# A change to a kernel

A Trainium2 kernel in raw Bass. Each change is traced through the code before it is run; then its result is given, and at the end why.

## The inputs

From the reference program:

~~~python
D_MODEL = 1024
BATCH = 1
SEQ = 512
DEPTH = 1
HEAD_DIM = 64
N_BRANCHES = 4
BRANCH_WIDTH = D_MODEL // 4
A_HEADS = BRANCH_WIDTH // HEAD_DIM
A_PATTERNS = ((128, 1), (512, 4), (2048, 16))
A_BLOCK = 128
B_HEADS = BRANCH_WIDTH // HEAD_DIM
B_LATENT = D_MODEL // 16
IDX_HEADS = 8
IDX_DIM = 32
TOPK_MAX = 256
TOPK_DIV = 4
Q_BLOCK = 128
C_HEADS = 4
C_KEY_DIM = 32
C_VAL_DIM = BRANCH_WIDTH // C_HEADS
C_GATE_RANK = 16
C_GATE_TAU = 16.0
C_CHUNK = 64
D_HEADS = 4
D_HEAD_SIZE = BRANCH_WIDTH // D_HEADS
D_DECAY_RANK = 16
D_ICLR_RANK = 16
D_GATE_RANK = 32
D_GN_EPS = 64e-5
D_IN_WIDTH = 3 * BRANCH_WIDTH + D_DECAY_RANK + D_ICLR_RANK + D_GATE_RANK
RPB_BUCKETS = 32
RPB_MAX_DIST = 2048
RPB_HEADS = A_HEADS + B_HEADS
MOE_GROUPS = 4
MOE_PER_GROUP = 8
MOE_EXPERTS = MOE_GROUPS * MOE_PER_GROUP
MOE_TOPK = 2
MOE_HIDDEN = 256
DN_ALPHA = (2 * DEPTH) ** 0.25
DN_BETA = (8 * DEPTH) ** -0.25
LN_EPS = 1e-5
IN_WIDTH = sum(w for _, w in IN_SPLITS)
DEPTH_2 = 2
GRID_W = 64
def setup_inputs(seed=0):
    out = dict(first_inputs(seed))
    for name, value in second_inputs(seed + 1).items():
        if name != "x":
            out[name + "_2"] = value
    return out
def setup_inputs(seed=0):
    import zlib
    import numpy as np
    out = dict(_drawn_inputs(seed))
    spreads = {}
    factors = {'b_kv_gain': 3.473,
     'c_norm_gain': 3.212,
     'd_w2': 3.517,
     'd_a0': 3.596,
     'd_k_k': 8.0,
     'd_k_a': 3.297,
     'd_gn_w': 4.162,
     'd_gn_b': 8.0,
     'router_g_bias': 6.278,
     'router_e_bias': 6.493,
     'norm_mem_g_2': 8.0,
     'ret_norm_g_2': 6.73,
     'pool_scale_2': 4.256,
     'na_q_norm_g_2': 8.0,
     'na_k_norm_g_2': 8.0,
     'na_rpb_2': 56.615,
     'mem_q_norm_g_2': 8.0,
     'mem_k_norm_g_2': 8.0,
     'norm_ffn_g_2': 2.965}
    for name, (base, spread) in spreads.items():
        noise = np.random.default_rng([zlib.crc32(name.encode()), seed]).standard_normal(out[name].shape)
        drawn = base * np.exp(spread * noise) if base else spread * noise
        out[name] = __import__('jax').numpy.asarray(drawn.astype(out[name].dtype))
    for name, factor in factors.items():
        out[name] = (out[name] * factor).astype(out[name].dtype)
    return out
~~~

## The kernel

This version passes the check below. Parts that the changes do not touch are left out, as marked.

~~~python
import math
from contextlib import ExitStack, contextmanager
import numpy as np
import concourse.bass as bass
from concourse import mybir
F32 = mybir.dt.float32
F32R = mybir.dt.float32r
ALU = mybir.AluOpType
ACT = mybir.ActivationFunctionType
AX = mybir.AxisListType
SEQ, D, FF, LAYERS, EXPERTS = 512, 1024, 2816, 2, 32
KT = D // 128
# ... lines 13 to 21 left out
FIRST_CHUNKS = 37
MOE_CHUNKS = 3
LAYER_CHUNKS = 66
# ... lines 25 to 28 left out
OVERFLOW = 2 * (-(-(2 * SEQ // (ROWS + 1)) // 2))
# ... lines 30 to 34 left out
RING = 17
# ... lines 36 to 40 left out
EARLY_CHUNKS = len(EARLY) // 2
# ... lines 42 to 48 left out
KEPT = CONST["up_same"]
# ... lines 50 to 59 left out
NA_TABLE = 60
class Kernel:
    def __init__(self, nc, dram):
        self.nc, self.dram, self.tensors = nc, dram, 0
        self.cleared_before, self.stages, self.together = ExitStack(), 0, None
class Order:
    def __init__(self, engine, sem):
        self.engine, self.sem, self.n = engine, sem, 0
# ... lines 68 to 71 left out
class Stream:
    def __init__(self, nc, ctx, dram):
        self.dram = dram
# ... lines 75 to 78 left out
        self.rounded = ctx.enter_context(nc.semaphore("w_rounded"))
        self.split = ctx.enter_context(nc.semaphore("w_split"))
        self.used = ctx.enter_context(nc.semaphore("w_used"))
        self.blocks = 0
# ... lines 83 to 97 left out
    def load(self, sp, upto=None):
# ... lines 99 to 123 left out
    def subtract(self, engine, upto=None):
# ... lines 125 to 146 left out
    def product(self, pe, out, moving, start, stop):
        hi, lo = self.take(pe)
        self.released(pe.matmul(out, hi, moving[0], start=start, stop=False))
        pe.matmul(out, hi, moving[1], start=False, stop=False)
        return pe.matmul(out, lo, moving[0], start=False, stop=stop)
# ... lines 152 to 160 left out
    with memory(k, w_hi=("r", SLOTS, CHUNK), w_lo=("r", SLOTS, CHUNK)) as (k.ws.hi, k.ws.lo):
        yield
@contextmanager
def halves_of_activations(k):
    with memory(k, xh=("r", KT, SEQ), xl=("r", KT, SEQ)) as (k.xh, k.xl):
        yield
class EarlyGates:
    def __init__(self, k, nc, ctx, first_chunk, tiles, banks, out):
# ... lines 169 to 173 left out
        self.rounded = ctx.enter_context(nc.semaphore("gate_rounded"))
        self.split = ctx.enter_context(nc.semaphore("gate_split"))
        self.blocks = self.n_copied = self.n_stored = self.n_rounded = self.n_split = 0
# ... lines 177 to 185 left out
    def prepare(self, act):
        for j in range(self.n_rounded, min(self.tiles, self.n_copied + 2)):
            act.wait_ge(self.loaded[j // 2 % 2], 16 * (j // 4 + 1))
            if j >= 2:
                act.wait_ge(self.made, j - 1)
            act.activation(self.hi[:, j % 2, :], self.part(j), ACT.Copy).then_inc(self.rounded, 1)
            self.n_rounded = j + 1
# ... lines 193 to 215 left out
        end = self.n_copied + n
# ... lines 217 to 232 left out
    def end(self, sp):
        assert self.n_stored == self.tiles
        for s in self.stored:
            sp.wait_ge(s, 8 * self.tiles)
# ... lines 237 to 244 left out
        with together(k, drained=drained), stage(k, *names) as out:
# ... lines 246 to 253 left out
def together(k, drained=False):
    nc = k.nc
    held, sems = ExitStack(), []
    with nc.Block(no_gpsimd_drain=not drained) as block:
        k.together = (block, held, sems)
        yield
        k.together = None
    k.cleared_before.close()
    k.cleared_before = held
    engines = (nc.sync, nc.scalar, nc.vector, nc.tensor, nc.gpsimd)
    for n, s in enumerate(sems):
        engines[n % len(engines)].sem_clear(s)
@contextmanager
def memory(k, **shapes):
    with ExitStack() as ctx:
        out = []
        for name, shape in shapes.items():
            dt = F32
            if shape[0] in ("r", "i"):
                dt, shape = (F32R if shape[0] == "r" else mybir.dt.int32), shape[1:]
            k.tensors += 1
            out.append(ctx.enter_context(k.nc.sbuf_tensor(f"{name}_{k.tensors}", [128, *shape], dt)))
        yield out[0] if len(out) == 1 else out
# ... lines 277 to 284 left out
        k.ws.load(sp, upto=1)
        k.ws.n_loaded = 1
# ... lines 287 to 329 left out
        k.ws.n_split = 1
    return names, dict(sync=sync, scalar=scalar, gpsimd=gpsimd, tensor=tensor, vector=vector)
def project(k, tiles, out, token_major, moving=None, n_moving=SEQ, first=None, aside=None, memory_aside=None,
            order=None, selection=None):
    ws = k.ws
# ... lines 335 to 435 left out
    with memory(k, nrm=((13 if mean else 4), n)) as b:
        yield b[:, 0:2, :], b[:, 0:3, :], b[:, 3, :], b[:, 4, :] if mean else None, b[:, 5:13, :] if mean else None
def norm_programs(k, src, gain, bias, eps, mean, buffers, hi=None, lo=None, out=None, n=SEQ, loads=()):
    ones = const(k, "ones")
    sq, y, rstd, mu, cent = buffers
# ... lines 441 to 471 left out
        act.activation(rstd, rstd, ACT.Exp, scale=-0.5).then_inc(rstd_ready, 1)
# ... lines 473 to 511 left out
    return names, dict(sync=sync, tensor_start=tensor_start, tensor=tensor, scalar=scalar, vector=vector)
def halve_programs(k, gain, wait_tile):
    names = ("tile_rounded", "tile_done")
    def scalar(act, t, tile_rounded, tile_done):
        wait_tile(act, t)
        act.activation(k.xh[:, t, :], k.res[:, t, :], ACT.Identity, scale=gain(t)).then_inc(tile_rounded, 1)
    def vector(dve, t, tile_rounded, tile_done):
        dve.wait_ge(tile_rounded, t + 1)
        dve.scalar_tensor_tensor(k.xl[:, t, :], k.res[:, t, :], gain(t), k.xh[:, t, :].bitcast(F32), ALU.mult,
                                 ALU.subtract).then_inc(tile_done, 1)
    return names, dict(scalar=scalar, vector=vector)
# ... lines 523 to 532 left out
    ws = k.ws
    late = [u for u in range(4 * KT) if u not in early]
    with memory(k, yh=("r", KT, SEQ), yl=("r", KT, SEQ), mh=("r", KT, SEQ), ml=("r", KT, SEQ), sig=(2, SEQ),
                part=(2, SEQ), ahead=(4, SEQ)) as (yh, yl, mh, ml, sig, part, ahead):
# ... lines 537 to 540 left out
        product_names, product = product_programs(k, KT, mh, ml, scale_residual,
                                                  [(len(late) + i) % 4 for i in range(2)])
# ... lines 543 to 680 left out
    ws = k.ws
    bank = [k.bank[b] for b in banks]
# ... lines 683 to 704 left out
    return names, dict(tensor=tensor, vector=vector)
# ... lines 706 to 720 left out
        act.activation(k.rstd, k.rstd, ACT.Exp, scale=-0.5).then_inc(rstd_ready, 1)
# ... lines 722 to 728 left out
    return names, dict(tensor=tensor, scalar=scalar, scalar_end=scalar_end, vector=vector)
# ... lines 730 to 741 left out
    with memory(k, att_p=(6, SEQ), att_s=(6, 4)) as (prob, small), \
# ... lines 743 to 892 left out
                    step(dve.tensor_tensor(y, y, kept["work"][:, p, :], ALU.mult))
# ... lines 894 to 911 left out
                            step(dve.tensor_tensor(p, b, u["bias"], ALU.add))
                            terms = p, u["select"]
                        dve.tensor_tensor_reduce(p, *terms, -u["scale"], LARGEST, ALU.add, ALU.min,
                                                 small[:, i % 6, 0:1]).then_inc(biased, 1)
# ... lines 916 to 946 left out
    return names, dict(loads=loads, loads_end=loads_end, scalar=scalar, tensor=tensor, vector=vector)
# ... lines 948 to 968 left out
        act.activation(total, total, ACT.Exp, scale=-0.5).then_inc(mem_rstd_ready, 1)
# ... lines 970 to 990 left out
    return names, dict(loads=loads, loads_end=loads_end, scalar=scalar, tensor=tensor, tensor_end=tensor_end,
                       vector=vector, vector_end=vector_end)
# ... lines 993 to 995 left out
    with memory(k, hn_sq=(2, SEQ), hn_r=(len(jobs), SEQ)) as (sq, r), \
# ... lines 997 to 1056 left out
    squares, rstd = ckv_work[:, 0, :], ckv_work[:, 1, :]
# ... lines 1058 to 1165 left out
    return names, dict(loads=loads, scalar=scalar, tensor=tensor, vector=vector)
# ... lines 1167 to 1178 left out
        return act.activation(tmp, tmp, ACT.Exp, scale=-1.0)
    def log(act):
        return act.activation(tmp, tmp, ACT.Ln, bias=k.eps[:, 3:4])
# ... lines 1182 to 1185 left out
        last = chunked(cum)[:, :, 63:64].to_broadcast([128, 8, 64])
# ... lines 1187 to 1189 left out
        act.activation(ki, cum, ACT.Exp, scale=-1.0)
# ... lines 1191 to 1197 left out
    return dict(tensor=tensor, absolute=absolute, least=least, exponent=exponent, log=log, sum=total, left=left,
                up_to=up_to, rest=rest, scale=scale)
def mixers_ab(k, pj, av, bias_dram, select, kvt, decays):
    yb = k.yb
    kvt = kvt.rearrange("p (t n) -> p t n", n=128)
    with memory(k, strips=(4, STRIP), moved=(SEQ,)) as (strips, moved):
# ... lines 1204 to 1219 left out
        for i, head in [(i, 2 * pair + half) for pair in range(4) for i in range(4) for half in range(2)]:
# ... lines 1221 to 1230 left out
            units.append(dict(q=q, keys=keys, n=n, scale=0.125, strip=head, values=values, pair=2 * b + h // 2,
                              bias=strips[:, head % 4, 384 - 128 * i:384 - 128 * i + n],
# ... lines 1233 to 1257 left out
    with memory(k, e_tmp=(SEQ,), kut=(4, 128), att=(4, 4, 128), st=(8, 256)) as (tmp, kut, att, st):
# ... lines 1259 to 1329 left out
def mixer_d(k, pj, av, cv, scratch):
# ... lines 1331 to 1345 left out
    with memory(k, tl=(SEQ,), zs=(2, 4)) as (tl, zs):
# ... lines 1347 to 1479 left out
    return dict(y=[k.yb[:, 6, :], k.yb[:, 7, :]], bonus=bonus, gate=ga, weight=lambda p: p1("gn_w", p),
                bias=lambda p: p1("gn_b", p), eps=k.eps[:, 2:3])
def delta_chunks(k, at, bt, kt, rt, vt, btt, ktt, zs, free):
    SETS, LAG = 15, 3
# ... lines 1484 to 1495 left out
    before = lambda c, n: SETS * (c // 2) + n
    taken_before = lambda c, n: len(on_vector) * (c // 2) + sum(m < n for m in on_vector)
    copied_before = lambda c, n: len(on_scalar) * (c // 2) + sum(m < n for m in on_scalar)
    with memory(k, d_own=(9, SEQ), d_r=(2, 256), d_u=(2, 256), d_z=(2, 64)) as (own, rr_all, uu_all, z), \
# ... lines 1500 to 1704 left out
def moe(k, gain1, bias1, gain2, bias2):
    ws = k.ws
    c0 = FIRST_CHUNKS - EARLY_CHUNKS
    expert0 = FIRST_CHUNKS
    assert ws.n_loaded == c0 and ws.n_split == c0 and ws.blocks == 16 * c0
    ws.skipped, ws.limit = EARLY_CHUNKS + EXPERTS * MOE_CHUNKS + LAYERS * MEM_CHUNKS, None
    ws.plan(0)
    ws.to_load = c0 + SLOTS
    ident, ones, up, numbers = const(k, "ident"), const(k, "ones"), const(k, "up"), const(k, "count")
# ... lines 1714 to 1716 left out
    with memory(k, ring=(RING - RELOADED - 4, CHUNK), work=(13 * SEQ,), xt=(3, KT * 128), xtm=(4, D),
# ... lines 1718 to 1763 left out
        squares = [work[:, D * n:D * n + D].rearrange("p (t n) -> p t n", n=128) for n in (2, 3)]
# ... lines 1765 to 1774 left out
        mem_out = [slots[n[1] % RING][:, 0:2 * SEQ] for n in mem_numbers]
        keys_bank, values_bank = (k.bank[6], k.bank[7]), (k.bank[3], k.bank[1])
        logit_rows = nrm[0:36, 6, :]
        halves = [slice(0, SEQ), slice(SEQ, 2 * SEQ)]
        tile = lambda t: slice(128 * t, 128 * t + 128)
# ... lines 1780 to 1785 stand in the diff
                engine.wait_ge(over_in[PASS_CHUNKS * (n % 2) + 2 * part + side], 16 * (n // 2 + 1))
            else:
                own = number(b, part, side)
                loads = sum(PASS_ORDER[c // PASS_CHUNKS][0] == "base" for c in range(own % RING, own + 1, RING))
                engine.wait_ge(chunk_in[own % RING], 16 * loads)
        def wait_used(engine, c):
            b, part = c // PASS_CHUNKS, c % PASS_CHUNKS // 2
            if part < 2:
                engine.wait_ge(g_used, 2 * b + part + 1)
            else:
                engine.wait_ge(y_ready, 2 * b + 2)
        def wait_released(engine, b, part, side):
            if number(b, part, side) >= RING:
                wait_used(engine, number(b, part, side) - RING)
        @block.sync
        def _(sp):
# ... lines 1802 to 1836 left out
            ws.to_load = c0 + SLOTS + 1
            ws.load(sp)
            sp.dma_start(k.par2[:, :], k.dram["params2"][0, :, :]).then_inc(params_in, 16)
# ... lines 1840 to 1846 stand in the diff
            weight_rows = ws.dram.rearrange("c p n -> (c p) n")
# ... lines 1848 to 1892 left out
        def _(pe):
# ... lines 1894 to 1980 left out
            def memory_keys(i, p):
# ... lines 1982 to 1985 left out
                if p:
                    last.then_inc(mem_ready, 1)
            def memory_values(i, q):
# ... lines 1989 to 1992 left out
                if q:
                    last.then_inc(mem_ready, 1)
# ... lines 1995 to 1999 left out
                memory_values(0, q)
# ... lines 2001 to 2013 stand in the diff
                    pe.wait_ge(y_low, PASSES)
                    pe.wait_ge(y_high, PASSES)
                if q == 1:
                    pe.wait_ge(mem_copied, 2)
                if q == 3:
                    pe.wait_ge(mem_copied, 3)
                for t in range(KT):
                    last = pe.transpose(k.bank[2 * q + t // 4][:, tile(t % 4)], xtm[:, q, tile(t)], ident)
# ... lines 2022 to 2033 stand in the diff
                act.wait_ge(rows_turned, n + 1)
                act.activation(xtm[:, n // 2, halves[n % 2]], k.bank[2 + n % 2][:, :], ACT.Copy).then_inc(rows_out, 1)
            def rows_low(b):
# ... lines 2037 to 2039 left out
                act.activation(xt[:, b % 3, halves[0]], k.bank[2][:, :], ACT.Copy).then_inc(x_low, 1)
            def y_out_low(b):
# ... lines 2042 to 2044 left out
                act.activation(y_rows[b % 2][:, 0:SEQ], k.bank[4][:, :], ACT.Copy).then_inc(y_low, 1)
# ... lines 2046 to 2048 left out
            act.activation(logit_rows, k.bank[4][0:36, :], ACT.Identity, bias=route_bias).then_inc(logits_copied, 1)
# ... lines 2050 to 2057 left out
            for u, c in enumerate(grid_order):
# ... lines 2059 to 2061 left out
                act.dma_start(k.grid_dram[:, SEQ * c:SEQ * c + SEQ], grid_rows[u][0:n_grid, :]).then_inc(grid_stored, 16)
# ... lines 2063 to 2073 left out
            def rows_to_features(q):
                act.wait_ge(back_turned, 2 * q + 1)
                for t in range(4):
# ... lines 2077 to 2098 stand in the diff
                act.wait_ge(rstd_done, 4 * q + 1)
                act.activation(rstd, rstd, ACT.Exp, scale=-0.5).then_inc(rstd_done, 1)
                act.wait_ge(rstd_done, 4 * q + 2)
                act.activation(shift, mean, ACT.Copy, scale=rstd).then_inc(rstd_done, 1)
                act.wait_ge(rstd_done, 4 * q + 3)
                act.activation(shift, shift, ACT.Copy, scale=-1.0).then_inc(rstd_done, 1)
                act.wait_ge(rstd_done, 4 * q + 4)
# ... lines 2106 to 2117 stand in the diff
            step = Order(dve, order)
            bc = lambda ap, n: ap.to_broadcast([128, 4, n])
# ... lines 2120 to 2213 left out
            blocks = numbers[:, 0:OVERFLOW].rearrange("p (b e) -> p b e", e=1).to_broadcast([128, OVERFLOW, 32])
# ... lines 2215 to 2245 left out
            def rows_to_features(q):
# ... lines 2247 to 2250 left out
                last.then_inc(res_ready2, 1)
            for q in range(4):
# ... lines 2253 to 2256 left out
                for half in range(2):
                    step(dve.bn_stats(stats[:, q, 6 * half:6 * half + 6], xtm[:, q, halves[half]]))
                dve.bn_aggr(moments[:, q, 0:2], stats[:, q, :]).then_inc(summed_y, 1)
# ... lines 2260 to 2266 stand in the diff
    assert ws.blocks == 16 * chunk0 and ws.to_split == chunk0 + 10
    heads = [(pj[:, T2[n] + p, :], par(g)) for n, g in (("nq", "naq"), ("nk", "nak"), ("mq", "memq")) for p in range(2)]
    heads.append((mk[:, :, :].rearrange("p a n -> p (a n)"), par("memk")))
    eighth = (0, 1, 4, 5)
    first_turn, last_turn = T2["rq"], T2["rq"] + 3
    tables = k.dram["tables"]
    at = 2 * SEQ + 2 * STRIP
    sq, r = k.yb[:, 0:2, :], k.yb[:, 2:4, :]
    cos, sin, turned = (k.yb[:, j, :] for j in (4, 5, 6))
    rotate, blk = const(k, "rotate"), const(k, "blk64")
# ... lines 2277 to 2286 stand in the diff
                   "pool_ready", "pool_product", "pool_scaled", "rows_ready", "rows_copied", "factors_turned",
                   "grid_in", "vector_order", *half_names) as (
                block, mats_in, mem_in, tables_in, strips_in, share_in,
                product_ready, product_copied, head_squared, head_summed, head_log, head_rstd, head_done,
                rotated, rotated_read, abs_ready, exp_ready, gamma_ready, powers_ready, decays_ready,
                pool_ready, pool_product, pool_scaled, rows_ready, rows_copied, factors_turned, grid_in, order,
# ... lines 2293 to 2300 stand in the diff
                    tables_in, 16)
                sp.dma_start(k.mats2[:, :], k.dram["mats2"][i, :, :]).then_inc(mats_in, 16)
                sp.dma_start(work[:, 0:2 * STRIP], tables[:, 2 * SEQ:at]).then_inc(strips_in, 16)
# ... lines 2304 to 2312 stand in the diff
            def _(pe):
                def head_sum(t):
# ... lines 2315 to 2319 left out
                def rotation(t):
                    pe.wait_ge(product_copied, t + 1)
# ... lines 2322 to 2325 left out
                for j in range(T2_TILES):
                    if j >= 4:
# ... lines 2328 to 2340 stand in the diff
                                                const(k, "ident"))
# ... lines 2342 to 2350 left out
                for m in range(2):
                    if m:
                        pe.wait_ge(product_copied, T2_TILES)
                    else:
                        pe.wait_ge(rotated_read, 4)
                    for t in range(KT):
# ... lines 2357 to 2363 left out
                        still = [(k.xh[:, t, 128 * q:128 * q + 128], k.xl[:, t, 128 * q:128 * q + 128]) for q in range(4)]
                        last = ws.product_tm(pe, [k.bank[4 - 4 * m + q][:, 0:256] for q in range(4)], still, 2, t == 0,
                                             t == KT - 1)
# ... lines 2367 to 2379 stand in the diff
                        if j >= 2:
# ... lines 2381 to 2383 left out
                        act.activation(sq[:, j % 2, :], heads[j][0], ACT.Square).then_inc(head_squared, 1)
                    if j == 0:
                        act.wait_ge(abs_ready, 1)
                        act.activation(lgam[:, 1, :], lgam[:, 1, :], ACT.Exp, scale=-1.0).then_inc(exp_ready, 1)
                        act.wait_ge(exp_ready, 1)
                        act.activation(lgam[:, 1, :], lgam[:, 1, :], ACT.Ln, bias=k.eps[:, 3:4]).then_inc(gamma_ready, 1)
                    if 1 <= j <= len(heads):
# ... lines 2391 to 2394 left out
                        if t in eighth:
                            act.activation(r[:, t % 2, :], k.bank[4 + t % 2][:, :], ACT.Ln, scale=1.0,
                                           bias=k.eps[:, 5:6]).then_inc(head_log, 1)
                        else:
                            act.activation(r[:, t % 2, :], k.bank[4 + t % 2][:, :], ACT.Ln, scale=1.0 / 64,
                                           bias=eps).then_inc(head_log, 1)
# ... lines 2401 to 2412 left out
            def _(dve):
# ... lines 2414 to 2437 left out
                def pool_sums(p):
# ... lines 2439 to 2446 left out
                    if p == 0:
# ... lines 2448 to 2461 stand in the diff
                        step(dve.tensor_scalar(lgam[:, 2, :], g, 0.0, None, ALU.min))
                    if j == 1:
                        dve.wait_ge(gamma_ready, 1)
                        step(dve.tensor_tensor(lgam[:, 2, :], lgam[:, 2, :], lgam[:, 1, :], ALU.subtract))
# ... lines 2466 to 2492 left out
    return dict(decays_ready=decays_ready, pool_scaled=pool_scaled, rows_copied=rows_copied, grid_in=grid_in)
# ... lines 2494 to 2497 left out
def retention(k, pj, rv, decays, prepared):
    with memory(k, wsc=(2, 4, SEQ)) as wsc:
        with stage(k, "scores_ready", "scores_used", "out_ready", "out_copied", "silu_done") as (
# ... lines 2501 to 2509 left out
            def _(pe):
                for t in range(10):
                    if t < 8:
                        p, j = divmod(t, 4)
                        if t == 0:
                            pe.wait_ge(prepared["pool_scaled"], 2)
                        if t >= 2:
                            pe.wait_ge(scores_used, 2 * t - 2)
                        for half in range(2):
                            rows = slice(64 * half, 64 * half + 64)
                            pe.matmul(score_bank(2 * t + half)[:, :], pj[rows, T2["rk"] + p, 128 * j:128 * j + 128],
                                      pj[rows, T2["rq"] + p, :], start=True, stop=True).then_inc(scores_ready, 1)
                    if t >= 2:
                        p, j = divmod(t - 2, 4)
                        if t == 2:
                            pe.wait_ge(prepared["rows_copied"], 2)
                        pe.wait_ge(scores_used, 2 * (t - 2) + 2)
                        for half in range(2):
                            rows = slice(64 * half, 64 * half + 64)
                            h = 2 * p + half
                            last = pe.matmul(out_bank(h)[rows, :], rv[:, j, 64 * h:64 * h + 64],
                                             wsc[:, half, j, :], start=j == 0, stop=j == 3)
                        last.then_inc(out_ready, 1)
            @block.vector
            def _(dve):
                dve.wait_ge(prepared["decays_ready"], 4)
                for u in range(16):
                    t, half = divmod(u, 2)
                    p, j = divmod(t, 4)
                    h = 2 * p + half
# ... lines 2540 to 2545 left out
                for p in range(2):
                    dve.wait_ge(out_ready, 4 * p + 4)
                    for half in range(2):
                        rows = slice(64 * half, 64 * half + 64)
                        dve.tensor_copy(k.yb[rows, p, :], out_bank(2 * p + half)[rows, :]).then_inc(out_copied, 1)
    return out_copied
def grid_bias_loads(bias, grid_dram, i):
    out = []
    for half in range(2):
        for h in range(4):
# ... lines 2556 to 2562 stand in the diff
            pj, rv, nv, mk, mv):
# ... lines 2564 to 2570 stand in the diff
                for q, h in order:
                    rows = slice(64 * (h % 2), 64 * (h % 2) + 64)
                    cols = slice(128 * q, 128 * q + 128)
                    b = bias[:, h, 7 - 2 * q:15 - 2 * q, :].rearrange("p r c -> p (r c)")
                    units.append(dict(q=pj[rows, T2["nq"] + h // 2, cols], keys=pj[rows, T2["nk"] + h // 2, :],
                                      n=SEQ, scale=1.0, bias=b, select=None, strip=None, rows=rows, cols=cols,
                                      values=[nv[:, j, 64 * h:64 * h + 64] for j in range(4)], pair=h // 2))
                for q, h in order:
                    rows = slice(64 * (h % 2), 64 * (h % 2) + 64)
                    cols = slice(128 * q, 128 * q + 128)
                    units.append(dict(q=pj[rows, T2["mq"] + h // 2, cols], keys=mk[rows, h // 2, :], n=256,
                                      scale=1.0, bias=None, select=None, strip=None, rows=rows, cols=cols,
                                      values=[mv[:, j, 64 * h:64 * h + 64] for j in range(2)], pair=2 + h // 2))
                attention(k, units, [k.yb[:, 4 + p, :] for p in range(4)],
                          work[:, :].rearrange("p (a n) -> p a n", n=SEQ), first_score_bank=4,
# ... lines 2586 to 2604 stand in the diff
    units = 4 * KT
    ffn_bank = lambda j, m: k.bank[4 + 2 * (j % 2) + m]
    with memory(k, ha=("r", nf, SEQ), hb=("r", nf, SEQ)) as (fh, fl):
        yh, yl, mh, ml = fh[:, 0:KT, :], fh[:, KT:2 * KT, :], fl[:, 0:KT, :], fl[:, KT:2 * KT, :]
        sig, part, silu = k.yb[:, 0:3, :], k.yb[:, 3:5, :], k.yb[:, 5:7, :]
# ... lines 2610 to 2623 left out
        root_names, root = root_programs(k, eps, part, k.bank[2])
# ... lines 2625 to 2628 left out
        with stage(k, "gate_ready", "gate_scaled", "sigmoid_ready", "branch_ready", "banks_free", "branch_rounded",
# ... lines 2630 to 2636 left out
            out_sems, root_sems, down_sems, end_sems, tile_sems, next_sems = (
                sems[e - n:e] for e, n in zip(ends, cuts))
            out_added, down_added = out_sems[2], down_sems[2]
            log_ready, rstd_ready = root_sems[3], root_sems[4]
            halves = halve_programs(k, gain, lambda engine, t: engine.wait_ge(out_added, t + 1))[1]
# ... lines 2642 to 2735 left out
            def _(dve):
# ... lines 2737 to 2769 left out
                for j in range(nf):
                    dve.wait_ge(act_ready, j + 1)
                    dve.tensor_tensor(silu[:, j % 2, :], ffn_bank(j, 0)[:, :], k.rstd, ALU.mult).then_inc(act_scaled, 1)
# ... lines 2773 to 2778 left out
                if out is None:
                    dve.wait_ge(params_in, 16)
                for dt in range(KT):
                    down["vector"](dve, dt, *down_sems)
                    if out is None:
                        end_root["vector"](dve, dt, *end_sems)
                        next_halves["vector"](dve, dt, *next_sems)
    def sum_squares(pe):
        pe.wait_ge(log_ready, 1)
# ... lines 2788 to 2794 stand in the diff
    with stage(k) as (block,):
        @block.sync
        def _(sp):
            for c in (end + 1, end + 2):
                sp.wait_ge(ws.loaded[c % SLOTS], 16 * (c // SLOTS + 1))
def build(nc, dram):
    with ExitStack() as ctx:
        k = Kernel(nc, dram)
        ctx.callback(lambda: k.cleared_before.close())
        k.bank = [ctx.enter_context(nc.psum_tensor(f"bank{b}", [128, 512], F32)) for b in range(8)]
        k.ws = Stream(nc, ctx, dram["weights"])
        k.gathered = [ctx.enter_context(nc.semaphore(f"gathered{n}")) for n in range(3)]
        k.over_in = [ctx.enter_context(nc.semaphore(f"over_in{n}")) for n in range(2 * PASS_CHUNKS)]
        k.scattered = [ctx.enter_context(nc.semaphore(f"scattered{n}")) for n in range(2)]
        k.res, k.consts, k.par1, k.par2, k.mats1, k.mats2, k.eps = ctx.enter_context(memory(
            k, res=(KT, SEQ), consts=(KEPT,), par1=(P1_COLS,), par2=(P2_COLS,), mats1=(512,), mats2=(256,), eps=(6,)))
# ... lines 2811 to 2814 left out
        k.grid_dram = nc.dram_tensor("grid_bias", (LAYERS * NA_TABLE, 4096), F32, kind="Internal").ap()
# ... lines 2816 to 2821 left out
        k.ws.limit = PROJECT_CHUNKS
        k.rstd = k.mats1[:, 0:SEQ]
        with halves_of_activations(k), memory(k, yb=(KT, SEQ), first_consts=(CONSTS - KEPT,)) as (k.yb, k.first_consts):
# ... lines 2825 to 2850 left out
            gate_sems.close()
        with memory(k, before_halves=(RELOADED, CHUNK)) as k.before_halves:
# ... lines 2853 to 2864 stand in the diff
    return w.reshape(k // 128, 128, f // 128, 128).transpose(2, 0, 1, 3).reshape(-1, 128, 128)
# ... lines 2866 to 2882 left out
def weight_stream(v):
# ... lines 2884 to 2906 left out
    for l in range(LAYERS):
        w2 = v["w_in_2"][l]
        sec = [w2[:, 256 * n:256 * n + 256] for n in range(9)]
        rq, rk, rv, rg, pv, nq, nk, nv, mq = sec
# ... lines 2911 to 2962 left out
def layer_tables():
# ... lines 2964 to 2969 left out
    behind = np.maximum(384 + p - x, 0).astype(np.float32)
# ... lines 2971 to 3044 left out
def kernel(**inputs):
# ... lines 3046 to 3049 left out
    dram = {k: nc.dram_tensor(k, x.shape, F32, kind="ExternalInput").ap() for k, x in arrays.items()}
    dram["outT"] = nc.dram_tensor("outT", (128, 8, SEQ), F32, kind="ExternalOutput").ap()
# ... lines 3052 to 3055 left out
~~~

## The check

Each version is built for the chip and then run in the instruction-level simulator with its race detector on. The run must end, and the outputs must be finite and agree with the reference within bounds. A version can fail by a data race, a semaphore race, a deadlock, NaN or inf, wrong values, a read of memory that it has not written, or a refusal by the build. The simulator fills memory that was never written with NaN and refuses most reads of bytes that still belong to an earlier tile. The race detector takes semaphore waits and drains, with what follows from them, as order. Queue order serves between TensorE's matmuls and transposes, except in the row-tile case below; on another engine it does not order a compute instruction's write after an earlier compute instruction's read, whatever the distance. It also counts as data races, when nothing orders them, two engines on one PSUM bank and 32-partition quadrant, reads included; two matmuls from different row tiles of one tiling mode into one bank and quadrant; and two Pool instructions in which different Q7 cores both read or both write the same 16 partitions, the cores being counted from each operand's start partition. A wait on an engine's compute instruction covers its earlier compute instructions. Most reads of SBUF or PSUM bytes last written under another tensor's name are refused, padding included.

## Change 1, to the kernel above

~~~diff
--- before.py
+++ after.py
@@ -1780,6 +1780,42 @@
         side_rows = [slice(ROWS * s, ROWS * s + ROWS) for s in range(2)]
         columns_of = lambda t, side: slice(128 * t + ROWS * side, 128 * t + ROWS * side + ROWS)
         column = [n if kind == "base" else BASE_PASSES + n for kind, n in PASS_ORDER]
+        def square(act, q):
+            act.wait_ge(res_ready, q + 1)
+            act.wait_ge(res_ready2, q + 1)
+            if q >= 2:
+                act.wait_ge(square_used, q - 1)
+            act.activation(squares[q % 2], k.res[:, :, tile(q)], ACT.Square).then_inc(squared_rows, 1)
+        def memory_out(act, n):
+            i, part = divmod(n, 2)
+            act.wait_ge(mem_ready, n + 1)
+            act.activation(mem_out[i][:, halves[part]], (keys_bank, values_bank)[part][i][:, :], ACT.Copy).then_inc(
+                mem_copied, 1)
+        def sum_squares(pe, q):
+            pe.wait_ge(squared_rows, q + 1)
+            if q == 0:
+                pe.wait_ge(res_ready, 1)
+            for t in range(KT):
+                last = pe.matmul(k.bank[0][:, tile(q)], ones, squares[q % 2][:, t, :], start=t == 0, stop=t == KT - 1)
+            last.then_inc(square_used, 1)
+        def last_squares(act):
+            square(act, 3)
+            memory_out(act, 3)
+        def root_of_sum(act):
+            act.wait_ge(square_used, 4)
+            act.activation(k.rstd, k.bank[0][:, :], ACT.Ln, scale=1.0 / D, bias=k.eps[:, 1:2]).then_inc(log_ready, 1)
+            act.wait_ge(log_ready, 1)
+            act.activation(k.rstd, k.rstd, ACT.Exp, scale=-0.5).then_inc(log_ready, 1)
+        def wait_rows(engine, t):
+            if t == 0:
+                engine.wait_ge(params_in, 16)
+                engine.wait_ge(res_ready, 4)
+            if t == 4:
+                engine.wait_ge(res_ready2, 4)
+        def wait_memory(engine):
+            engine.wait_ge(mem_stored, 16 * LAYERS)
+        def wait_bank(engine):
+            engine.wait_ge(mem_copied, 2 * LAYERS)
         def wait_chunk(engine, b, part, side):
             kind, n = PASS_ORDER[b]
             if kind == "over":
@@ -1840,7 +1876,6 @@
             for i in range(LAYERS):
                 sp.wait_ge(mem_copied, 2 * i + 2)
                 sp.dma_start(k.kv_dram[i, :, :], mem_out[i]).then_inc(mem_stored, 16)
-            sp.wait_ge(params_in, 16)
             sp.wait_ge(mem_stored, 16 * LAYERS)
         @block.gpsimd
         def _(pool):
@@ -2001,13 +2036,6 @@
             pe.wait_ge(mem_in[1], 48)
             memory_keys(1, 0)
             behind = [lambda: memory_keys(1, 1), lambda: memory_values(1, 0), lambda: memory_values(1, 1)]
-            def sum_squares(q):
-                pe.wait_ge(squared_rows, q + 1)
-                if q == 0:
-                    pe.wait_ge(res_ready, 1)
-                for t in range(KT):
-                    last = pe.matmul(k.bank[0][:, tile(q)], ones, squares[q % 2][:, t, :], start=t == 0, stop=t == KT - 1)
-                last.then_inc(square_used, 1)
             for q in range(4):
                 pe.wait_ge(normed, q + 1)
                 if q == 0:
@@ -2022,12 +2050,11 @@
                     if t % 4 == 3:
                         last.then_inc(back_turned, 1)
                 if q:
-                    sum_squares(q - 1)
+                    sum_squares(pe, q - 1)
                 if q == 1:
                     pe.wait_ge(res_ready2, 1)
-                if q < 3:
-                    behind[q]()
-            sum_squares(3)
+                if q != 2:
+                    behind[min(q, 2)]()
         @block.scalar
         def _(act):
             def rows_back(n):
@@ -2077,22 +2104,12 @@
                     last = act.activation(k.res[:, t, tile(q)], k.bank[2 * q][:, tile(t)], ACT.Identity, scale=gain2(t),
                                           bias=bias2(t))
                 last.then_inc(res_ready, 1)
-                act.wait_ge(res_ready, q + 1)
-                act.wait_ge(res_ready2, q + 1)
-                if q >= 2:
-                    act.wait_ge(square_used, q - 1)
-                act.activation(squares[q % 2], k.res[:, :, tile(q)], ACT.Square).then_inc(squared_rows, 1)
-            def memory_out(n):
-                i, part = divmod(n, 2)
-                act.wait_ge(mem_ready, n + 1)
-                act.activation(mem_out[i][:, halves[part]], (keys_bank, values_bank)[part][i][:, :], ACT.Copy).then_inc(
-                    mem_copied, 1)
             act.preload_act_table_set("natural_log_exp_and_others")
-            memory_out(0)
-            memory_out(1)
+            memory_out(act, 0)
+            memory_out(act, 1)
             for q in range(4):
                 if q == 2:
-                    memory_out(2)
+                    memory_out(act, 2)
                 mean, rstd, shift = moments[:, q, 0:1], moments[:, q, 2:3], moments[:, q, 3:4]
                 act.wait_ge(summed_y, q + 1)
                 act.activation(rstd, moments[:, q, 1:2], ACT.Ln, bias=k.eps[:, 4:5]).then_inc(rstd_done, 1)
@@ -2106,12 +2123,8 @@
                 act.activation(xtm[:, q, :], xtm[:, q, :], ACT.Identity, scale=rstd, bias=shift).then_inc(normed, 1)
                 if q:
                     rows_to_features(q - 1)
+                    square(act, q - 1)
             rows_to_features(3)
-            memory_out(3)
-            act.wait_ge(square_used, 4)
-            act.activation(k.rstd, k.bank[0][:, :], ACT.Ln, scale=1.0 / D, bias=k.eps[:, 1:2]).then_inc(log_ready, 1)
-            act.wait_ge(log_ready, 1)
-            act.activation(k.rstd, k.rstd, ACT.Exp, scale=-0.5).then_inc(log_ready, 1)
         @block.vector
         def _(dve):
             norm["vector"](dve, *norm_sems)
@@ -2260,7 +2273,10 @@
                 if q:
                     rows_to_features(q - 1)
             rows_to_features(3)
-def prepare(k, i, par, eps, pj, rv, nv, mk, mv, work, lgam, rcol, grid_loads, merged=None):
+    return dict(rstd_ready=(log_ready, 2), sum_squares=lambda pe: sum_squares(pe, 3), last_squares=last_squares,
+                root=root_of_sum, wait_rows=wait_rows, wait_memory=wait_memory, wait_bank=wait_bank,
+                halves_done=None, first_bank=2)
+def prepare(k, i, par, eps, pj, rv, nv, mk, mv, work, lgam, rcol, grid_loads, before):
     ws = k.ws
     ws.plan(KT * T2_TILES + 4 * KT)
     chunk0 = ws.n_split - 1
@@ -2277,10 +2293,11 @@
     n_pad = SEQ + 16
     share = k.yb[:, 0:2, :]
     decays = decay_strips(k, pj, work)
+    product_bank = lambda j: k.bank[(j + before["first_bank"]) % 4]
     with memory(k, region=(4 * n_pad,)) as region:
         padded = region[:, 0:2 * n_pad].rearrange("p (a n) -> p a n", n=n_pad)
         sums = region[:, 2 * n_pad:4 * n_pad].rearrange("p (a n) -> p a n", n=n_pad)
-        half_names, halves = halve_programs(k, lambda t: par("mix", t), lambda engine, t: None)
+        half_names, halves = halve_programs(k, lambda t: par("mix", t), before["wait_rows"])
         with stage(k, "mats_in", "mem_in", "tables_in", "strips_in", "share_in",
                    "product_ready", "product_copied", "head_squared", "head_summed", "head_log", "head_rstd", "head_done",
                    "rotated", "rotated_read", "abs_ready", "exp_ready", "gamma_ready", "powers_ready", "decays_ready",
@@ -2293,8 +2310,7 @@
                 *half_sems):
             @block.sync
             def _(sp):
-                if merged:
-                    sp.wait_ge(merged["rstd_ready"], 1)
+                sp.wait_ge(*before["rstd_ready"])
                 sp.dma_start(mk[:, :, :].rearrange("p a n -> p (a n)"), k.kv_dram[i, :, 0:SEQ]).then_inc(mem_in, 16)
                 sp.dma_start(mv[:, :, :].rearrange("p a n -> p (a n)"), k.kv_dram[i, :, SEQ:2 * SEQ]).then_inc(mem_in, 16)
                 sp.dma_start(k.yb[:, 4:6, :], tables[:, 0:2 * SEQ].rearrange("p (a n) -> p a n", n=SEQ)).then_inc(
@@ -2304,9 +2320,10 @@
                 ws.load(sp)
                 for dst, src in grid_loads:
                     sp.dma_start(dst, src).then_inc(grid_in, 16)
+                sp.wait_ge(grid_in, 16 * len(grid_loads))
             @block.gpsimd
             def _(pool):
-                if i == 0:
+                if not before["halves_done"]:
                     pool.wait_ge(half_sems[1], KT)
                 ws.subtract(pool)
             @block.tensor
@@ -2328,13 +2345,14 @@
                         pe.wait_ge(product_copied, j - 3)
                     for t in range(KT):
                         if j == 0:
-                            pe.wait_ge(merged["halves_done"] if merged else half_sems[1], t + 1)
-                        last = ws.product(pe, k.bank[j % 4][:, :], (k.xh[:, t, :], k.xl[:, t, :]), t == 0, t == KT - 1)
+                            pe.wait_ge(before["halves_done"] or half_sems[1], t + 1)
+                        last = ws.product(pe, product_bank(j)[:, :], (k.xh[:, t, :], k.xl[:, t, :]), t == 0, t == KT - 1)
                     last.then_inc(product_ready, 1)
-                    if merged and j == 0:
-                        merged["sum_squares"](pe)
-                    if merged and j == 1:
-                        pe.wait_ge(merged["rstd_ready"], 1)
+                    if j == 0:
+                        before["sum_squares"](pe)
+                    if j == 1:
+                        pe.wait_ge(*before["rstd_ready"])
+                        before["wait_bank"](pe)
                     if j == 2:
                         for q in range(4):
                             last = pe.transpose(k.bank[7][:, 128 * q:128 * q + 128], k.rstd[:, 128 * q:128 * q + 128],
@@ -2367,13 +2385,13 @@
                     last.then_inc(rows_ready, 1)
             @block.scalar
             def _(act):
-                act.preload_act_table_set("natural_log_exp_and_others")
-                if i == 0:
+                if not before["halves_done"]:
                     for t in range(KT):
                         halves["scalar"](act, t, *half_sems)
+                before["last_squares"](act)
                 ws.round(act, chunk0 + 1)
-                if merged:
-                    merged["root"](act)
+                before["root"](act)
+                before["wait_memory"](act)
                 for j in range(T2_TILES):
                     if j < len(heads):
                         act.wait_ge(product_copied, j + 1)
@@ -2448,14 +2466,14 @@
                         dve.wait_ge(share_in, 16)
                     step(dve.tensor_tensor(sums[:, p, 0:SEQ], sums[:, p, 0:SEQ], share[:, p, :], ALU.mult))
                     dve.tensor_tensor(sums[:, p, 0:SEQ], sums[:, p, 0:SEQ], pv, ALU.subtract).then_inc(pool_ready, 1)
-                if i == 0:
+                if not before["halves_done"]:
                     for t in range(KT):
                         halves["vector"](dve, t, *half_sems)
-                if merged:
-                    dve.wait_ge(merged["rstd_ready"], 1)
+                dve.wait_ge(*before["rstd_ready"])
+                before["wait_memory"](dve)
                 for j in range(T2_TILES):
                     dve.wait_ge(product_ready, j + 1)
-                    dve.tensor_tensor(pj[:, j, :], k.bank[j % 4][:, :], k.rstd, ALU.mult).then_inc(product_copied, 1)
+                    dve.tensor_tensor(pj[:, j, :], product_bank(j)[:, :], k.rstd, ALU.mult).then_inc(product_copied, 1)
                     if j == 0:
                         step(dve.tensor_scalar(lgam[:, 0, :], g, -1.0, None, ALU.mult))
                         dve.tensor_tensor(lgam[:, 1, :], lgam[:, 0, :], g, ALU.max).then_inc(abs_ready, 1)
@@ -2556,7 +2574,7 @@
             src = bass.AP(tensor=grid_dram.tensor, offset=(NA_TABLE * i + 15 * h) * 4096, ap=[[64, 64], [4096, 15], [1, 64]])
             out.append((bias[64 * half:64 * half + 64, h, half:half + 15, :], src))
     return out
-def mix(k, i, merged):
+def mix(k, i, before, between):
     par = lambda n, j=0: k.par2[:, P2[n] + j:P2[n] + j + 1]
     eps = k.eps[:, 1:2]
     with memory(k, pj2=(T2_TILES, SEQ), rv=(4, 256), nv=(4, 256), mk=(2, 256), mv=(2, 256)) as (
@@ -2564,7 +2582,8 @@
         with memory(k, work=(2048,), lgam=(3, 8), rcol=(4,)) as (work, lgam, rcol):
             with memory(k, na_bias=(4, 16, 64)) as bias:
                 prepared = prepare(k, i, par, eps, pj, rv, nv, mk, mv, work, lgam, rcol,
-                                   grid_bias_loads(bias, k.grid_dram, i), merged)
+                                   grid_bias_loads(bias, k.grid_dram, i), before)
+                between()
                 retained = retention(k, pj, rv, decay_strips(k, pj, work), prepared)
                 units = []
                 order = [(q, 2 * pair + half) for pair in range(2) for q in range(4) for half in range(2)]
@@ -2586,19 +2605,27 @@
                           biases_in=(prepared["grid_in"], 128),
                           kept=dict(ready=(retained, 4), rows=[k.yb[:, p, :] for p in range(2)], gain=lambda p: par("ret", p), eps=eps,
                                     gate=lambda p: pj[:, T2["rg"] + p, :], work=pj[:, T2["pv"]:T2["pv"] + 2, :]))
-def layers(k, c0):
+def layers(k, first_mixer_end):
     col = lambda n: lambda t: k.par2[:, P2[n] + t:P2[n] + t + 1]
     def end(i):
         out = k.dram["outT"] if i == LAYERS - 1 else None
-        merged = merge_and_feed_forward(k, col("ffn"), col("mix"), k.eps[:, 1:2], k.dram["params2"][i + 1, :, :], out)
-        assert k.ws.blocks == 16 * (c0 + (i + 1) * LAYER_CHUNKS)
-        return merged
-    with together(k):
-        mix(k, 0, None)
-    for i in range(1, LAYERS):
-        with together(k):
-            mix(k, i, end(i - 1))
-    end(LAYERS - 1)
+        return merge_and_feed_forward(k, col("ffn"), col("mix"), k.eps[:, 1:2], k.dram["params2"][i + 1, :, :], out)
+    with ExitStack() as joint:
+        joint.enter_context(together(k, drained=True))
+        before = first_mixer_end()
+        def close():
+            joint.pop_all().close()
+            joint.enter_context(together(k))
+        with halves_of_activations(k), memory(k, layer_yb=(KT, SEQ)) as k.yb:
+            c0 = k.ws.blocks // 16
+            mix(k, 0, before, close)
+            close()
+            for i in range(1, LAYERS):
+                mix(k, i, end(i - 1), lambda: None)
+                close()
+            end(LAYERS - 1)
+            assert k.ws.blocks == 16 * (c0 + LAYERS * LAYER_CHUNKS)
+    return c0
 def merge_and_feed_forward(k, gain, next_gain, eps, next_params, out):
     ws = k.ws
     nf = FF // 128
@@ -2788,7 +2815,9 @@
         end_root["tensor"](pe, *end_sems)
     def root_of_sum(act):
         end_root["scalar_end"](act, *end_sems)
-    return dict(halves_done=next_sems[1], rstd_ready=end_sems[4], sum_squares=sum_squares, root=root_of_sum)
+    nothing = lambda *_: None
+    return dict(halves_done=next_sems[1], rstd_ready=(end_sems[4], 1), sum_squares=sum_squares, last_squares=nothing,
+                root=root_of_sum, wait_rows=nothing, wait_memory=nothing, wait_bank=nothing, first_bank=0)
 def drain_weights(k, c0):
     ws = k.ws
     end = c0 + LAYERS * LAYER_CHUNKS
@@ -2853,12 +2882,8 @@
             pass
         ctx.enter_context(halves_of_weights(k))
         par = lambda n, j: k.par1[:, P1[n] + j:P1[n] + j + 1]
-        moe(k, lambda t: par("ln_g", t), lambda t: par("ln_b", t), lambda t: par("ln_g", 8 + t),
-            lambda t: par("ln_b", 8 + t))
-        ctx.enter_context(halves_of_activations(k))
-        c0 = k.ws.blocks // 16
-        with memory(k, layer_yb=(KT, SEQ)) as k.yb:
-            layers(k, c0)
+        c0 = layers(k, lambda: moe(k, lambda t: par("ln_g", t), lambda t: par("ln_b", t), lambda t: par("ln_g", 8 + t),
+                                   lambda t: par("ln_b", 8 + t)))
         drain_weights(k, c0)
 def fm_blocks(w):
     k, f = w.shape
~~~

### Trace

1. Diff inventory.
- moe helpers: `square`, `memory_out`, `sum_squares`, `last_squares` and `root_of_sum` move to function level (squares in `work`, bank 0, `square_used`, `log_ready`). `wait_rows`, `wait_memory` and `wait_bank` are new.
- moe sync: the `params_in` wait goes.
- moe tensor: `sum_squares(3)` leaves, and `behind[2]` moves from q=2 to q=3.
- moe scalar: the square of q=3, `memory_out(3)` and the root leave.
- moe returns a dict of semaphores and closures.
- prepare: `before` replaces `merged`; `product_bank(j)` is bank (j+first_bank)%4; sync gains a final `grid_in` wait; the table preload goes.
- mix: `between()` is called after prepare and before retention.
- layers: moe and the first prepare share one `together`, and `close` ends and reopens it. build allocates xh, xl and yb inside layers.
- merge_and_feed_forward returns `rstd_ready` as a pair, plus no-op waits.

2. PSUM with first_bank=2: j=0,1,2,3 use banks 2,3,0,1. Does bank 0 meet the root's read? After j=1, PE waits for `log_ready` at 2, reached only after the Ln read of bank 0 and the Exp. Product j=2 comes later. Bank 1 is `values_bank[1]`, read by `memory_out(3)`; `wait_bank` asks for `mem_copied` at 4 before j=2. Bank 3 is `values_bank[0]`, and PE has waited `mem_copied` at 2 at q=1.
Bank 2 held the q=1 transposes and is read by rows_to_features(1). PE's product j=0 waits on half_sems, which follow `wait_rows` (`res_ready` at 4). The banks are ordered.

3. Circular wait in the joined part? Scalar: halves (res_ready 4, then res_ready2 4 at t=4), square(3) needing `square_used` at 2, then `memory_out(3)` needing `mem_ready` at 4. PE gives `square_used` 1, 2, 3 at q=1, 2, 3, and at q=3 runs `memory_values(1, 1)`, the fourth `mem_ready`. None of these needs anything later from scalar: sum_squares(2) needs square(2), issued inside the loop at q=3 before the last rows_to_features.
PE then does product j=0 from the halves, then sum_squares(3), giving `square_used` 4. Scalar's root follows `ws.round(act, chunk0 + 1)`, so `log_ready` reaches 2 and opens sync, PE and vector. No cycle appears in the printed lines.

4. Is `par2` ready for the halves? Scalar waits `params_in` at 16 at t=0. Vector reads `gain(t)` after `tile_rounded`, which follows that wait. Sync's lost wait is therefore replaced for its readers.

5. Memory: moe's tensors are given back before xh, xl and yb are allocated, though square(3) and PE's sum_squares(3) still use `squares[1]` in moe's `work`, columns 3072 to 4095. Whether xh or xl covers those columns or the ring slots that `memory_values(1, 1)` reads depends on RELOADED, `slots` and `mem_numbers`, which are left out. Later writes are gated: loads into mk, mv and yb by `log_ready` 2, and writes to pj by that and `mem_stored` 32. The overlap of xh and xl stays undecided.

6. The kv_dram read in prepare: sync still waits `mem_stored` at `16 * LAYERS`=32 at moe's end, before the mk and mv loads on the same queue. Closed.

7. The new `between()`. For i=0 it is `close`: `joint.pop_all().close()` resumes `together` after its yield. That ends the Block, closes the previous `cleared_before`, keeps this one's `held`, and then runs `for n, s in enumerate(sems): engines[n % len(engines)].sem_clear(s)`. Which semaphores are in `sems`? The registration inside `stage` is left out, but `k.together = (block, held, sems)` exists for stages to use, and prepare's stage was opened while that tuple was set. On that reading `decays_ready`, `pool_scaled`, `rows_copied` and `grid_in` are all cleared to 0.

8. Who uses them afterwards? Next comes `retention(k, pj, rv, decay_strips(k, pj, work), prepared)`, in the new `together`. PE at t=0: `pe.wait_ge(prepared["pool_scaled"], 2)`. Vector first: `dve.wait_ge(prepared["decays_ready"], 4)`. PE at t=2: `prepared["rows_copied"]`, 2. Attention then gets `biases_in=(prepared["grid_in"], 128)`.
Their increments belong to prepare's engine programs, inside the ended Block. Retention's printed programs increment none of the four. Before the change, prepare and retention shared one `together`, so no clear fell between them.

9. Could something satisfy these waits? The diff leaves retention's waits unchanged, and prepare's returned dict still names the old semaphores. The added `sp.wait_ge(grid_in, 16 * len(grid_loads))` lands the eight loads (2 halves by 4 heads, value 128) before the Block ends, but does not keep the value past the clear. `held` keeps the semaphores allocated, so the names still build.
With `decays_ready` at 0, vector stops before its first `scores_used`. PE either stops at `pool_scaled` or, if that passes, stops at t=2 on `scores_used` >= 2. The Block never ends.

10. Could the wait slip ahead of the clear? The clears are dealt over five engines after the Block, and no printed barrier follows them. A wait might see the old value first, which would be an unordered clear. `decays_ready` is entry 18 and `pool_scaled` entry 21 of 29 in prepare's list, the last stage of that `together`. Their clears come near the end of each engine's share, and the waiting engine first runs its own share. `rows_copied`, wanted only at t=2, comes later still. The hang is the likelier observation.

11. Remaining places: the second `close()` after mix(0) and those in the loop separate whole mixes; for i=1 `between` does nothing, so its prepared waits live. `end(i - 1)` runs inside the same `together` as mix(i), so `end_sems` survive.

12. Weighing: the clear between prepare and retention is met on the first mixer and leaves waits for 4, 2, 2 and 128 on zeroed semaphores. A semaphore race is the second reading of the same fault, and the xh overlap is only undecided. The forecast is a hang in retention.

Verdict before the run: it deadlocks (chance of passing: 7 in 100).

### Result

The version failed with a semaphore race.

~~~text
SemaphoreRace: PE (I-9750) clears semaphore 232:decays_ready_13 from 4 to 0 and is not ordered after DVE (I-9819)'s wait for it >= 4, which this update can make false again: on hardware the wait may pass before that, after it, or never.
~~~

## Trying a fix

Steps 7 to 10 found it: `close` as `between()` makes PE (I-9750) clear 232:`decays_ready_13` from 4 to 0, unordered with DVE's wait (I-9819) for 4 in `retention`. All four handed-on semaphores must keep their values past that clear, whoever waits on them.

~~~diff
--- before.py
+++ after.py
@@ -2299,13 +2299,16 @@
         sums = region[:, 2 * n_pad:4 * n_pad].rearrange("p (a n) -> p a n", n=n_pad)
         half_names, halves = halve_programs(k, lambda t: par("mix", t), before["wait_rows"])
+        decays_ready, pool_scaled, rows_copied, grid_in = [
+            k.lasting.enter_context(k.nc.semaphore(f"lasting_{name}_{i}"))
+            for name in ("decays_ready", "pool_scaled", "rows_copied", "grid_in")]
         with stage(k, "mats_in", "mem_in", "tables_in", "strips_in", "share_in",
                    "product_ready", "product_copied", "head_squared", "head_summed", "head_log", "head_rstd", "head_done",
-                   "rotated", "rotated_read", "abs_ready", "exp_ready", "gamma_ready", "powers_ready", "decays_ready",
-                   "pool_ready", "pool_product", "pool_scaled", "rows_ready", "rows_copied", "factors_turned",
-                   "grid_in", "vector_order", *half_names) as (
+                   "rotated", "rotated_read", "abs_ready", "exp_ready", "gamma_ready", "powers_ready",
+                   "pool_ready", "pool_product", "rows_ready", "factors_turned",
+                   "vector_order", *half_names) as (
                 block, mats_in, mem_in, tables_in, strips_in, share_in,
                 product_ready, product_copied, head_squared, head_summed, head_log, head_rstd, head_done,
-                rotated, rotated_read, abs_ready, exp_ready, gamma_ready, powers_ready, decays_ready,
-                pool_ready, pool_product, pool_scaled, rows_ready, rows_copied, factors_turned, grid_in, order,
+                rotated, rotated_read, abs_ready, exp_ready, gamma_ready, powers_ready,
+                pool_ready, pool_product, rows_ready, factors_turned, order,
                 *half_sems):
             @block.sync
@@ -2833,4 +2836,5 @@
         k.bank = [ctx.enter_context(nc.psum_tensor(f"bank{b}", [128, 512], F32)) for b in range(8)]
         k.ws = Stream(nc, ctx, dram["weights"])
+        k.lasting = ctx
         k.gathered = [ctx.enter_context(nc.semaphore(f"gathered{n}")) for n in range(3)]
         k.over_in = [ctx.enter_context(nc.semaphore(f"over_in{n}")) for n in range(2 * PASS_CHUNKS)]
~~~

The four semaphores leave the stage's list, so no `together` clears them; each layer has its own set, starting at zero, and the waits for 4, 2, 2 and 128 stay true after `close`. The first joined part needs no more semaphores than before; the second mixer finds four fewer free, which likely fits. The undecided overlap of `xh` and `xl` with memory of `moe` remains the main risk, with any fault that only shows after retention begins. Chance of passing: 77 in 100.

The patched version passed the check.

The run confirms that four semaphores outside the stage's list close the race, and that the undecided overlap of `xh` and `xl` raised no fault in the check; the patched version was not run on a chip. The patch cures the fault and keeps the split. It gives up the clearing and early release of eight semaphores. That no `together` clears semaphores outside a stage's list rests on the registration inside `stage`, which is left out; the run agrees with it. "must keep their values" is too strong: dropping the first mixer's four waits after `close` would likely also do, if the end of the Block orders the engines, which the printed lines do not show.

## Why change 1 failed

The rule comes from the check's terms and the message: a clear must be ordered with every wait that it can make false again. Before the change no `together` closed between `prepare` and `retention`, so the clears came after the waits.

A chip would be harmed too: the Trainium skill's overview says engines run in parallel and synchronize only through semaphores, and the message says the wait may never pass.

The trace in hindsight. Steps 7 and 8 reached the cause; step 10 went wrong. It named "an unordered clear" and then ranked by likely timing: "the waiting engine first runs its own share". DVE's own share does not order PE's clear of `decays_ready` before DVE's wait. `n % len(engines)` with five engines showed that a semaphore's clearer is chosen by its place in the list, not by who waits on it. An unordered clear is a fault whatever value the wait sees, and it is what the run reported; step 12 carried the wrong ranking into the forecast of a hang. Step 9 took `decays_ready` as 0 as settled; the message only says the wait may pass or not.

The hang has one firmer basis that step 10 missed. Counting from 0 in the failing version's list, `decays_ready` is entry 18 and `rows_copied` entry 23, five apart. If registration follows the printed names, PE likely clears both, and its own wait for `rows_copied` comes after its own clear. No run showed that hang; the race is reported first.

Step 5's undecided overlap stands on lines that the patched version shares, and the check did not object.

To carry over. When a change closes a semaphore scope between a producer and a consumer, list every wait in later code on that scope's semaphores and find which engine clears each one. A clear on another engine with nothing ordering it against the wait is a semaphore race, even where a hang would also follow. A clear that is ordered before the wait, and after the last increment, leaves the wait unmet instead.
